# A change to a kernel

A Trainium2 kernel in Tile. Each change is traced through the code before it is run; then its result is given, and at the end why.

## The inputs

From the reference program:

~~~python
D_MODEL = 2048
BATCH = 1
SEQ = 256
DEPTH = 1
GRID_W = 64
CTX_LEN = 256
EPS = 1e-6
N_MOD = 6
GLA_HEADS = 4
GLA_DK = D_MODEL // 2
GLA_DV = D_MODEL
GLA_HK = GLA_DK // GLA_HEADS
GLA_HV = GLA_DV // GLA_HEADS
GLA_RANK = 16
GLA_NORMALIZER = 16.0
GLA_CHUNK = 64
SSD_DI = 2 * D_MODEL
SSD_HEADDIM = 64
SSD_HEADS = SSD_DI // SSD_HEADDIM
SSD_GROUPS = 8
SSD_HPG = SSD_HEADS // SSD_GROUPS
SSD_STATE = 128
SSD_CONV = 3
SSD_CHUNK = 128
SSD_CONV_CH = SSD_DI + 2 * SSD_GROUPS * SSD_STATE
PEER_HEADS = 8
PEER_NKEYS = 128
PEER_EXPERTS = PEER_NKEYS * PEER_NKEYS
PEER_DKEY = 256
PEER_TOPK = 16
PEER_BLOCK = 128
IN_SIZES = (GLA_DK, GLA_DK, GLA_DV, GLA_DV, GLA_RANK, GLA_RANK,
            SSD_DI, SSD_CONV_CH, SSD_HEADS, SSD_HEADS, 2 * D_MODEL)
IN_COLS = sum(IN_SIZES)
IN_SPLITS = [int(s) for s in np.cumsum(IN_SIZES)[:-1]]
kernel_name = 'hybrid_gla_ssd_peer_prefix_block'
_first_inputs = setup_inputs
_narrow_inputs = setup_inputs
~~~

The reference program's inputs, by name, type and shape:

~~~text
x: float32 [1, 256, 2048]
c: float32 [1, 2048]
ctx: float32 [1, 256, 2048]
c_ctx: float32 [2048]
w_ada: float32 [1, 2048, 12288]
b_ada: float32 [1, 12288]
norm1_w: float32 [1, 2048]
w_in: float32 [1, 2048, 20640]
b_gate: float32 [1, 4096]
w_lr2_f: float32 [1, 16, 1024]
b_lr_f: float32 [1, 1024]
w_lr2_b: float32 [1, 16, 1024]
b_lr_b: float32 [1, 1024]
gla_norm_w: float32 [1, 512]
w_gla_out: float32 [1, 2048, 2048]
conv_w: float32 [1, 3, 3, 6144]
conv_b: float32 [1, 6144]
a_log_f: float32 [1, 64]
a_log_b: float32 [1, 64]
dt_bias_f: float32 [1, 64]
dt_bias_b: float32 [1, 64]
d_skip: float32 [1, 64]
ssd_norm_w: float32 [1, 4096]
w_ssd_out: float32 [1, 4096, 2048]
w_o: float32 [1, 2048, 2048]
norm2_w: float32 [1, 2048]
peer_wq: float32 [1, 2048, 2048]
peer_keys: float32 [1, 8, 2, 128, 128]
peer_u: float32 [1, 16384, 2048]
peer_v: float32 [1, 16384, 2048]
final_norm_w: float32 [2048]
~~~

## The kernel

This version passes the check below. Parts that the changes do not touch are left out, as marked.

~~~python
from collections import deque
from contextlib import ExitStack
import numpy as np
import concourse.bass as bass
import concourse.tile as tile
from concourse import mybir
from concourse._compat import with_exitstack
F32 = mybir.dt.float32
F32R = mybir.dt.float32r
U32 = mybir.dt.uint32
AF = mybir.ActivationFunctionType
OP = mybir.AluOpType
AX = mybir.AxisListType
PSUM = bass.MemoryType.PSUM
DRAM = bass.MemoryType.DRAM
P = 128
D = 2048
T = 256
KT = D // P
EPS = 1e-6
NLE = "natural_log_exp_and_others"
BACK = 14
class Stream:
    def __init__(self, nc, pool, loads, splits):
        self.nc, self.pool, self.loads, self.splits = nc, pool, loads, splits
        self.plan, self.raw, self.done = [], {}, {}
        self.cur = self.nd = self.ns = 0
        self.limit = self.side = None
    def _load(self, i):
        if self.side and not self.plan[i][1]:
            t = self.side[0].tile([P, 1024], F32, name="raw0", tag="raw0", bufs=self.side[1])
        else:
            t = self.pool.tile([P, 1024], F32, name="raw", tag="raw", bufs=self.loads - self.splits)
        self.nc.sync.dma_start(t, self.plan[i][0])
        self.raw[i] = t
    def _split(self, i):
        t = self.raw.pop(i)
        if self.plan[i][1]:
            hi = self.pool.tile([P, 1024], F32R, name="hi", tag="hi", bufs=self.splits + 1)
            lo = self.pool.tile([P, 1024], F32R, name="lo", tag="lo", bufs=self.splits + 1)
            self.nc.scalar.activation(hi, t, AF.Copy)
            self.nc.vector.tensor_sub(lo, t, hi.bitcast(F32))
            self.done[i] = (hi, lo)
        else:
            self.done[i] = t
    def ahead(self):
        n = len(self.plan) if self.limit is None else self.limit
        while self.nd < min(n, self.cur + self.loads):
            self._load(self.nd)
            self.nd += 1
        while self.ns < min(n, self.cur + self.splits):
            self._split(self.ns)
            self.ns += 1
    def get(self):
        self.cur += 1
        self.ahead()
        return self.done.pop(self.cur - 1)
class Pairs(list):
    def __getitem__(self, at):
        p, k, tok = at
        return list.__getitem__(self, k // 2)[p, k % 2, tok]
@with_exitstack
def hybrid_block_kernel(ctx, tc, A, out, dbg):
    nc = tc.nc
    ctx.enter_context(tc.manual_schedule())
    mm_ = nc.tensor.matmul
    mark = dbg["mark"] if dbg else lambda s: None
    consts = ctx.enter_context(tc.tile_pool(name="consts", bufs=1))
    streams = ctx.enter_context(tc.tile_pool(name="streams", bufs=1))
    dram = ctx.enter_context(tc.tile_pool(name="dram", bufs=1, space=DRAM))
    psum = ctx.enter_context(tc.tile_pool(name="psum", bufs=1, space=PSUM))
    st = Stream(nc, streams, 7, 3)
    def mmbank(shape=(P, 512)):
        return psum.tile(list(shape), F32, name="mm", tag="mm", bufs=4)
    def scbank(shape=(P, 512)):
        return psum.tile(list(shape), F32, name="sc", tag="sc", bufs=3)
    def cload(name, shape):
        t = consts.tile(list(shape), F32, name=name)
        nc.gpsimd.dma_start(t, A[name])
        return t
    def f_chunks(arr, f):
        return [(arr[f, h], True) for h in range(arr.shape[1])]
    W = A["w_f"]
    Q0, K0, R0, Z0, X0, B0, C0, DT, LR, G0 = 0, 8, 16, 32, 64, 96, 104, 112, 113, 114
    RIDE, FILL = 2, 6
    units = [("k", 0, 0), ("k", 0, 1), ("q", 0, 0)]
    for hd in range(1, 4):
        units += [("k", hd, 0), ("k", hd, 1), ("q", hd, 0), ("r", hd - 1, 0), ("v", hd, 0)]
    gl = deque(("gl", i, 0) for i in range(16))
    units.append(("r", 3, 0))
    for g in range(8):
        units += [("xs", g, 0), gl.popleft(), ("xs", g, 1), ("C", g, 0), ("xs", g, 2), ("B", g, 0), ("xs", g, 3),
                  ("z", g, 0), ("z", g, 1)]
    units += list(gl)
    def ada_chunks(b):
        return [(A["w_ada"][b, i], False) for i in range(8)]
    def v_chunks(hd, q):
        return [(A["w_v"][hd, 2 * q + i], True) for i in range(2)]
    def unit_chunks(u):
        k, a, b = u
        first, n = {"k": (K0 + 2 * a + b, 1), "q": (Q0 + 2 * a, 2), "r": (R0 + 4 * a, 4), "xs": (X0 + 4 * a + b, 1),
                    "B": (B0 + a, 1), "C": (C0 + a, 1), "z": (Z0 + 4 * a + 2 * b, 2), "gl": (G0 + 2 * a, 2),
                    "v": (0, 0)}[k]
        if k == "v":
            return sum((v_chunks(a, q) for q in range(4)), [])
        return sum((f_chunks(W, first + i) for i in range(n)), [])
    START = []
    for c in range(5):
        for i in range(16):
            if c < 4:
                START.append(("ada", (c, 4 + c)[i // 8], i % 8))
            if c and i % 2:
                START.append(("pv", c - 1, i // 2))
        if c < 4:
            START.append(("h", c, 0))
    plan = []
    for k, a, b in START:
        if k == "ada":
            plan.append((A["w_ada"][a, b], False))
        elif k == "pv":
            if b % 4 == 0:
                plan.append(v_chunks(0, a)[b // 4])
            if b == 0 and a % 2 == 0:
                plan += [(W[LR, a // 2], True), (W[DT, a // 2], True)]
    st.limit = len(plan)
    ride = [(A["w_ada"][b, i], False) for b in range(8, 24) for i in range(8)]
    nt = 0
    for u in units:
        for c in unit_chunks(u):
            plan.append(c)
            nt += 1
            if nt % RIDE == 0 and len(ride) > FILL:
                plan.append(ride.pop(0))
    assert len(ride) == FILL
    for f in range(16):
        plan += f_chunks(A["w_ga"], f)
    for f in range(16):
        plan += f_chunks(A["w_so"], f)
    for f in range(16):
        plan += f_chunks(A["w_o"], f)
    plan += ride
    QORD = [(j, e, h) for h in range(2) for j in range(2) for e in range(2)]
    QORD += [(j, e, h) for j in range(2, 8) for e in range(2) for h in range(2)]
    plan += [(A["w_q"][2 * j + e, h], True) for j, e, h in QORD]
    NB = 32
    for b in range(NB + BACK):
        for i in range(4):
            if b < NB:
                plan += f_chunks(A["u"], 4 * b + i)
            if b >= BACK:
                plan += [(A["v"][b - BACK, 2 * i + j], True) for j in range(2)]
    st.plan = plan
    xpool = ctx.enter_context(tc.tile_pool(name="hpool", bufs=1))
    es_h = ExitStack()
    hpool = es_h.enter_context(tc.tile_pool(name="hh", bufs=1))
    Hhi = hpool.tile([P, KT, 512], F32R, name="Hhi")
    Hlo = hpool.tile([P, KT, 512], F32R, name="Hlo")
    es_w = ExitStack()
    es_x = ExitStack()
    xp = es_x.enter_context(tc.tile_pool(name="xp", bufs=1))
    xc = xp.tile([P, KT, 512], F32, name="xc")
    cc = cload("cc", [P, KT, 2])
    for i in range(4):
        nc.scalar.dma_start(xc[:, 4 * i:4 * i + 4], A["xc"][:, 4 * i:4 * i + 4])
    st.side = (xp, 8)
    st.ahead()
    jp = xp.tile([P, P], F32, name="jp")
    nc.gpsimd.iota(jp, pattern=[[1, P]], base=0, channel_multiplier=-1, allow_small_or_imprecise_dtypes=True)
    ident = consts.tile([P, P], F32, name="ident")
    nc.vector.tensor_scalar(ident, jp, 0.0, None, op0=OP.is_equal)
    ones = consts.tile([P, P], F32, name="ones")
    nc.vector.memset(ones, 1.0)
    ones512 = consts.tile([P, 256], F32, name="ones512")
    nc.vector.memset(ones512, 1.0)
    eps = consts.tile([P, 1], F32, name="eps")
    nc.vector.memset(eps, EPS)
    maskF = consts.tile([P, P], F32, name="maskF")
    nc.vector.tensor_scalar(maskF, jp, 0.0, None, op0=OP.is_ge)
    maskB = consts.tile([P, P], F32, name="maskB")
    nc.vector.tensor_scalar(maskB, jp, 0.0, None, op0=OP.is_le)
    selF = consts.tile([P, 2, P], U32, name="selF")
    selB = consts.tile([P, 2, P], U32, name="selB")
# ... lines 183 to 185 left out
    b_ada = cload("b_ada", [P, 96])
    nw1 = cload("nw1", [P, KT])
    nw2 = cload("nw2", [P, KT])
    nwf = cload("nwf", [P, KT])
    b_lr = cload("b_lr", [P, 2, 8])
    glanw = cload("glanw", [P, 4])
    convw = cload("convw", [P, 48, 9])
    convb = cload("convb", [P, 48])
    alog = cload("alog", [P, 1])
    dtb = cload("dtb", [P, 1])
    dskip = cload("dskip", [P, 32])
    ssdnw = cload("ssdnw", [P, 32])
    b_gate = cload("b_gate", [P, 32])
    mods = consts.tile([P, 2, 96], F32, name="mods")
    cS = consts.tile([P, KT, 32], F32, name="cS")
    nc.vector.memset(cS, 0.0)
    nc.scalar.activation(cS[:, :, 0:2], cc, AF.Silu)
    nc.scalar.preload_act_table_set(NLE)
    def ada_piece(i, ps):
        raw = st.get().rearrange("p (k h n) -> p k h n", k=2, h=2)
        for j in range(2):
            for h in range(2):
                g = 2 * j + h
                mm_(ps[32 * g:32 * g + 32, :], cS[:, 2 * i + j, :], raw[:, j, h, :], start=i == 0, stop=i == 7,
                    tile_position=(0, 32 * g), skip_group_check=True)
    def ada_out(b, ps):
        sb = xpool.tile([P, 256], F32, name="adasb", tag="adasb", bufs=2)
        nc.scalar.activation(sb, ps, AF.Copy)
        yield
        yield
        p2 = scbank((P, 2, P))
        for t in range(2):
            nc.tensor.transpose(p2[:, t], sb[:, t * P:(t + 1) * P], ident)
        yield
        for h in range(2):
            dst = mods[:, :, 4 * b + 2 * h:4 * b + 2 * h + 2]
            nc.vector.tensor_reduce(dst.rearrange("p m t -> p t m"),
                                    p2.rearrange("p t (j h m) -> p h t m j", j=2, h=2)[:, h, :, 0:2, :],
                                    axis=AX.X, op=OP.add)
            nc.vector.tensor_add(dst, dst, b_ada[:, None, 4 * b + 2 * h:4 * b + 2 * h + 2].to_broadcast([P, 2, 2]))
        yield
    s1 = xp.tile([P, 2, KT], F32, name="s1")
    rs1 = xp.tile([P, 512], F32, name="rs1")
    def norm1():
        pst = scbank()
        for i in range(KT):
            sq = xp.tile([P, 512], F32, name="sq1", tag="sq1", bufs=2)
            nc.scalar.activation(sq, xc[:, i], AF.Square)
            mm_(pst, ones, sq, start=i == 0, stop=i == KT - 1)
            if i % 4 == 3:
                yield
        nc.scalar.activation(rs1, pst, AF.Ln, bias=eps, scale=1.0 / D)
        nc.scalar.activation(rs1, rs1, AF.Exp, scale=-0.5)
        for c in range(4):
# ... lines 240 to 242 left out
    def h_quad(c):
        q = slice(4 * c, 4 * c + 4)
        nc.vector.scalar_tensor_tensor(s1[:, :, q], mods[:, :, 16 + 4 * c:20 + 4 * c], 1.0,
                                       nw1[:, None, q].to_broadcast([P, 2, 4]), op0=OP.add, op1=OP.mult)
        for k in range(4 * c, 4 * c + 4):
            for m in range(2):
                s = slice(256 * m, 256 * m + 256)
                nc.vector.tensor_scalar(xc[:, k, s], xc[:, k, s], s1[:, m, k:k + 1], mods[:, m, k:k + 1],
                                        op0=OP.mult, op1=OP.add)
            nc.scalar.activation(Hhi[:, k], xc[:, k], AF.Copy)
            nc.vector.tensor_sub(Hlo[:, k], xc[:, k], Hhi[:, k].bitcast(F32))
    def mm3(ps, W2, h0, n, hi, lo, tok, start, stop):
        Whi, Wlo = (w.rearrange("p (k f) -> p k f", f=P) for w in W2)
        for j in range(n):
            k = h0 + j
            mm_(ps, Whi[:, j, :], hi[:, k, tok], start=start and j == 0, stop=False)
            mm_(ps, Whi[:, j, :], lo[:, k, tok], start=False, stop=False)
            mm_(ps, Wlo[:, j, :], hi[:, k, tok], start=False, stop=stop and j == n - 1)
    def v_part(pv, W2, k, j):
        Whi, Wlo = W2
        for tb in range(4):
            tok = slice(P * tb, P * tb + P)
            mm_(pv[tb], Hhi[:, k, tok], Whi[:, j, :], start=k == 0, stop=False)
            mm_(pv[tb], Hhi[:, k, tok], Wlo[:, j, :], start=False, stop=False)
            mm_(pv[tb], Hlo[:, k, tok], Whi[:, j, :], start=False, stop=k == KT - 1)
    def v_weights():
        return [w.rearrange("p (k f) -> p k f", k=2) for w in st.get()]
    bg, later = [], []
    ticks = 0
    ride_n, ride_ps = 0, None
    def step():
        todo = later[:]
        later.clear()
        for g in list(bg):
            if next(g, "end") == "end":
                bg.remove(g)
        for f in todo:
            f()
    def tick(riding=True):
        nonlocal ticks
        step()
        ticks += 1
        if riding and ticks % RIDE == 0 and ride_n < 128 - FILL:
            ride_piece()
    def ride_piece():
        nonlocal ride_n, ride_ps
        b, i = divmod(ride_n, 8)
        if i == 0:
            ride_ps = adb[:, b % 2]
        ada_piece(i, ride_ps)
        if i == 7:
            bg.insert(0, ada_out(8 + b, ride_ps))
        ride_n += 1
    def drain():
        while bg or later:
            step()
    XT, CT = slice(0, 256), slice(0, 512)
    adb = psum.tile([P, 2, 256], F32, name="ad")
    pv0 = [mmbank() for _ in range(4)]
    n1 = norm1()
    plr = pdt = None
    for k, a, b in START:
        if k == "ada":
            if b == 0:
                ps = adb[:, a // 4]
            ada_piece(b, ps)
            if b == 7:
                bg.append(ada_out(a, ps))
            elif b % 2:
                step()
            if a in (0, 4) and b % 2 == 0:
                next(n1, None)
        elif k == "h":
# ... lines 316 to 320 left out
        else:
            if b % 4 == 0:
                wv = v_weights()
            if b == 0:
                if a == 0:
                    plr, pdt = scbank(), scbank()
                if a % 2 == 0:
                    wl, wd = st.get(), st.get()
            if b % 2 == 0:
                v_part(pv0, wv, 4 * a + b // 2, b // 2 % 2)
            else:
                kt = 4 * a + b // 2
                for w2, pp in ((wl, plr), (wd, pdt)):
                    Whi, Wlo = (w.rearrange("p (k f) -> p k f", f=P)[:, kt % 8] for w in w2)
                    mm_(pp, Whi, Hhi[:, kt, CT], start=kt == 0, stop=False)
                    mm_(pp, Whi, Hlo[:, kt, CT], start=False, stop=False)
                    mm_(pp, Wlo, Hhi[:, kt, CT], start=False, stop=kt == KT - 1)
            if a == 3:
                step()
    es_x.close()
    wk = es_w.enter_context(tc.tile_pool(name="wk", bufs=1, reuse_waits="tile"))
    st.limit = st.side = None
    st.ahead()
    SZ = {"s1": 256, "s2": 512, "s4": 1024}
    NBUF = {"s1": 10, "s2": 22, "s4": 5}
    def wt(tag, shape, dtype=F32):
        assert int(np.prod(shape[1:])) <= SZ[tag]
        return wk.tile(list(shape), dtype, name=tag, tag=tag, bufs=NBUF[tag])
    lrS = wk.tile([32, 512], F32, name="lrS")
    nc.vector.tensor_copy(lrS, plr[0:32, :])
    o_d = dram.tile([P, KT, T], F32, name="o_d")
    y_d = dram.tile([P, 32, T], F32, name="y_d")
    g_d = dram.tile([P, 32, T], F32, name="g_d")
    cum_d = dram.tile([P, T], F32, name="cum_d")
    dec_d = dram.tile([P, 1], F32, name="dec_d")
    x1_d = dram.tile([P, KT, T], F32, name="x1_d")
    S = 1.0 / 16.0
    Df = wk.tile([P, 2, P], F32, name="Df")
    Db = wk.tile([P, 2, P], F32, name="Db")
# ... lines 360 to 362 left out
    def v_evac(hd, pv):
        Vt[hd] = []
        for tb in range(4):
            t = wt("s2", [P, 512])
            if tb % 2:
                nc.vector.tensor_copy(t, pv[tb])
            else:
                nc.scalar.activation(t, pv[tb], AF.Copy)
            Vt[hd].append(t)
    def decay(hd):
        w2 = wt("s2", [32, 2, 256])
        nc.gpsimd.dma_start(w2, A["w2"][:, hd])
        Bt[hd] = [wt("s4", [P, 2, 512]) for _ in range(2)]
        yield
        def one(d, k):
            pl = scbank()
            mm_(pl, w2[:, d, k * P:(k + 1) * P], lrS, start=True, stop=True)
            bias = b_lr[:, d, 2 * hd + k:2 * hd + k + 1]
            B = Bt[hd][d]
            yield
            ab, mn = wt("s2", [P, 512]), wt("s2", [P, 512])
            nc.scalar.activation(ab, pl, AF.Abs, bias=bias)
            nc.vector.tensor_scalar(mn, pl, bias, 0.0, op0=OP.add, op1=OP.min)
            nc.scalar.activation(ab, ab, AF.Exp, scale=-1.0)
            nc.scalar.activation(ab, ab, AF.Ln, bias=1.0)
            yield
            nc.vector.tensor_sub(mn, mn, ab)
            for n in range(2):
                s = slice(n * P, n * P + P) if d == 0 else slice(n * P + P - 1, n * P - 1 if n else None, -1)
                nc.vector.tensor_tensor_scan(B[:, k, s], ones512[:, :P], mn[:, s], 0.0, op0=OP.mult, op1=OP.add)
            if d == 0:
                o, s, z = slice(510, 255, -1), slice(511, 256, -1), 511
            else:
                o, s, z = slice(257, 512), slice(256, 511), 256
            nc.vector.tensor_tensor_scan(B[:, k, o], ones512[:, :255], mn[:, s], 0.0, op0=OP.mult, op1=OP.add)
            nc.vector.memset(B[:, k, z:z + 1], 0.0)
            yield
        jobs = [one(d, k) for d in range(2) for k in range(2)]
        live = []
        while jobs or live:
            if jobs:
                live.append(jobs.pop(0))
            live = [j for j in live if next(j, "end") != "end"]
            yield
    def gla(hd):
        K, Q, V = Kt[hd], Qt[hd], Vt[hd]
        P1 = scbank((P, 4, P))
        E = []
        def exps(d):
            B = Bt[hd][d]
# ... lines 413 to 423 left out
            for k in range(2):
                for n in range(2):
                    s = slice(n * P, n * P + P)
                    nc.scalar.activation(qd[:, k, s], B[:, k, s], AF.Exp, bias=sm[:, k, n:n + 1], scale=S)
                    nc.scalar.activation(kd[:, k, s], B[:, k, s], AF.Exp, bias=sm[:, k, 2 + n:3 + n], scale=-S)
            nc.scalar.activation(sm[:, :, 5:6], sm[:, :, 4:5], AF.Exp)
# ... lines 430 to 432 left out
        def prods(d):
            sm, qd, kd, qe, kc, ko, qc = E[d]
            sn, sf = slice(d * P, d * P + P), slice((1 - d) * P, (1 - d) * P + P)
            nc.vector.tensor_mul(qe, qe, Q)
            nc.vector.tensor_mul(kc, kc, K[:, :, 256:512])
            nc.vector.tensor_mul(qd, qd, Q)
            nc.vector.tensor_mul(kd, kd, K[:, :, 0:256])
            nc.vector.tensor_mul(ko, ko, K[:, :, sn])
            for k in range(2):
                nc.vector.tensor_scalar(qc[:, k], qe[:, k, sf], sm[:, k, 5:6], None, op0=OP.mult)
        def diag(d):
            qd, kd = E[d][1:3]
            for n in range(2):
                s = slice(n * P, n * P + P)
                for k in range(2):
                    mm_(P1[:, 2 * d + n], kd[:, k, s], qd[:, k, s], start=k == 0, stop=k == 1)
# ... lines 449 to 487 left out
        O = [wt("s2", [P, 2, 256]) for _ in range(2)]
        q2 = [wt("s2", [P, 2, 256]) for _ in range(2)]
        def part(h, po):
            for e in range(2):
                dv = slice((2 * h + e) * P, (2 * h + e) * P + P)
                for tb in range(4):
                    mm_(po[:, e], V[tb][:, dv], (Am if tb < 2 else Ac)[:, tb % 2], start=tb == 0, stop=tb == 3)
# ... lines 495 to 511 left out
        nc.scalar.activation(rs, pm, AF.Ln, bias=eps, scale=1.0 / 512)
# ... lines 513 to 521 left out
    ended = set()
    def gla_all():
        nxt = decay(0)
        for hd in range(4):
            yield from nxt
            while hd not in Vt or hd not in Qt:
                yield
            nxt = decay(hd + 1) if hd < 3 else iter(())
            for n, _ in enumerate(gla(hd)):
                if n >= 9:
                    next(nxt, None)
                yield
            ended.add(("gla", hd))
    tm = wk.tile([P, 8, P], F32, name="tm")
    decB = wk.tile([P, P], F32, name="decB")
    rows = (slice(0, 64), slice(64, 128))
    def dt_stage(pd):
        na = consts.tile([P, 1], F32, name="na")
# ... lines 540 to 542 left out
        nc.scalar.activation(u, pd, AF.Abs, bias=dtb)
# ... lines 544 to 612 left out
    def hb(row):
        return row[:, :, None].to_broadcast([P, 8, 64])
    def ssd(g):
# ... lines 616 to 618 left out
        def load_cum(i):
            t = wt("s4", [P, 2, 2, 256])
            h0 = 8 * g + 2 * i
            src = cum_d.rearrange("(d h) t -> d h t", d=2)[:, h0:h0 + 2, :]
            for d in range(2):
                nc.gpsimd.dma_start(t[:, d], src[None, d].to_broadcast([P, 2, 256]))
            return t
        def turn(tb):
            px = scbank()
            for f in range(4):
                nc.tensor.transpose(px[:, f * P:f * P + P], X[f][:, tb * P:tb * P + P], ident)
            return px
        def wide(t, px, row, eng):
            if eng is nc.vector:
                nc.vector.tensor_mul(v8(t), v8(px), hb(row))
            else:
                for h in range(8):
                    nc.scalar.activation(t[:, 64 * h:64 * h + 64], px[:, 64 * h:64 * h + 64], AF.Copy, scale=row[:, h:h + 1])
# ... lines 637 to 673 left out
        def seg(i):
            cu = cus[i]
            E = wt("s4", [P, 2, 2, 256])
            for d in range(2):
                for h in range(2):
                    r = 64 * d + 8 * g + 2 * i + h
                    for n in range(2):
                        s = slice(n * P, n * P + P)
                        nc.scalar.activation(E[:, d, h, s], cu[:, d, h, s], AF.Relu, bias=tm[:, 6 + n, r:r + 1], scale=-1.0)
            nc.scalar.activation(E, E, AF.Exp, scale=-1.0)
            nc.scalar.activation(cu, cu, AF.Exp)
            Es.append(E)
# ... lines 686 to 709 left out
        Y = wt("s4", [P, 4, 256])
        def weigh_(i):
            cu, E = cus[i], Es[i]
            c4 = cu.rearrange("p d h t -> p (d h) t")
            nc.vector.tensor_mul(c4, c4, C[:, None, :].to_broadcast([P, 4, 256]))
            for d in range(2):
                nc.vector.tensor_mul(E[:, d], E[:, d],
                                     cbm[d].rearrange("p n i -> p (n i)")[:, None, :].to_broadcast([P, 2, 256]))
# ... lines 718 to 733 left out
        def evac(i):
            f = 4 * g + i
            nc.vector.scalar_tensor_tensor(Y[:, i], X[i][:, 0:256], dskip[:, f:f + 1], ys[i], op0=OP.mult, op1=OP.add)
            nc.vector.tensor_mul(Y[:, i], Y[:, i], Z[i // 2][:, i % 2])
        for n in range(2):
# ... lines 739 to 743 left out
        for i in range(5):
            if i < 4:
                outs(i)
            if i < 2:
                cus.append(load_cum(i + 2))
            if i < 3:
                weigh_(i + 1)
            if i:
                evac(i - 1)
            if i < 2:
                seg(i + 2)
            if i < 4:
                yield
                yield
        q2 = wt("s4", [P, 4, 256])
        nc.scalar.activation(q2, Y, AF.Square)
        nc.gpsimd.tensor_tensor(q2[:, 0:2], q2[:, 0:2], q2[:, 2:4], op=OP.add)
        nc.gpsimd.tensor_tensor(q2[:, 0], q2[:, 0], q2[:, 1], op=OP.add)
        yield
        yield
        pm = scbank((P, 256))
        mm_(pm, ones, q2[:, 0], start=True, stop=True)
        yield
        rs = wt("s1", [P, 256])
        nc.scalar.activation(rs, pm, AF.Ln, bias=eps, scale=1.0 / 512)
        nc.scalar.activation(rs, rs, AF.Exp, scale=-0.5)
        yield
        for i in range(4):
            f = 4 * g + i
            nc.vector.scalar_tensor_tensor(Y[:, i], Y[:, i], ssdnw[:, f:f + 1], rs, op0=OP.mult, op1=OP.mult)
        nc.gpsimd.dma_start(y_d[:, 4 * g:4 * g + 4], Y)
        ended.add(("ssd", g))
        yield
    v_evac(0, pv0)
    bg += [dt_stage(pdt), gla_all()]
    def ftile(ps, tok):
        for h in range(2):
            mm3(ps, st.get(), 8 * h, 8, Hhi, Hlo, tok, h == 0, h == 1)
            tick()
    def pair():
        ps = mmbank((P, 2, 256))
        for e in range(2):
            ftile(ps[:, e], XT)
        return ps
    def wait(what):
        while what not in ended:
            step()
    def silu_group(g):
        for h in range(2):
            t = wt("s2", [P, 2, 256])
            nc.scalar.activation(t, Zt[g][h], AF.Silu)
            Zt[g][h] = t
        for o in Xt[g] + [Bm[g], Ct[g]]:
            nc.scalar.activation(o, o, AF.Silu)
        nc.scalar.preload_act_table_set(NLE)
        bg.append(ssd(g))
    def k_out(a, b, ps):
        nc.scalar.activation(Kt[a][:, b], ps, AF.Copy)
    def q_out(a, ps):
        Qt[a] = wt("s2", [P, 2, 256])
        nc.scalar.activation(Qt[a], ps, AF.Copy, scale=S)
    def r_out(a, pr):
        Rt[a] = []
        for ps in pr:
            t = wt("s2", [P, 2, 256])
            nc.scalar.activation(t, ps, AF.Silu)
            Rt[a].append(t)
        nc.scalar.preload_act_table_set(NLE)
    def gl_out(a, ps):
        t = op.tile([P, 2, 256], F32, name="mt", tag="mt", bufs=2) if op else wt("s2", [P, 2, 256])
        for e in range(2):
            nc.scalar.activation(t[:, e], ps[:, e], AF.Identity, bias=b_gate[:, 2 * a + e:2 * a + e + 1])
        nc.gpsimd.dma_start(g_d[:, 2 * a:2 * a + 2], t)
    es_o = ExitStack()
    op = None
    ohi, olo, yhi, ylo = [], [], [], []
    def split_in(pool, src, n, hi, lo):
        for i in range(n // 4):
            t = op.tile([P, 4, T], F32, name="yr", tag="yr", bufs=2)
            nc.gpsimd.dma_start(t, src[:, 4 * i:4 * i + 4])
            if i % 2 == 0:
                hi.append(pool.tile([P, 8, T], F32R, name="yh", tag="yh", bufs=n // 8))
                lo.append(pool.tile([P, 8, T], F32R, name="yl", tag="yl", bufs=n // 8))
            s = slice(4 * (i % 2), 4 * (i % 2) + 4)
            yield
            nc.scalar.activation(hi[-1][:, s], t, AF.Copy)
            nc.vector.tensor_sub(lo[-1][:, s], t, hi[-1][:, s].bitcast(F32))
    def open_out():
        nonlocal op
        es_w.close()
        op = es_o.enter_context(tc.tile_pool(name="op", bufs=1, side="right", reuse_waits="tile"))
        bg.append(split_in(op, o_d, 16, ohi, olo))
    for u in units:
        kind, a, b = u
        if op is None and ("ssd", 7) in ended and not later:
            open_out()
        mark(f"{kind}{a}")
        if kind == "k":
            if b == 0:
                Kt[a] = wt("s4", [P, 2, 512])
            ps = mmbank()
            ftile(ps, CT)
            later.append(lambda a=a, b=b, ps=ps: k_out(a, b, ps))
        elif kind == "q":
            ps = pair()
            later.append(lambda a=a, ps=ps: q_out(a, ps))
        elif kind == "v":
            pv = [mmbank() for _ in range(4)]
# ... lines 852 to 858 left out
        elif kind == "r":
            pr = [pair(), pair()]
            later.append(lambda a=a, pr=pr: r_out(a, pr))
        elif kind in ("xs", "B", "C"):
            nx = 1 if kind == "C" else 2
# ... lines 864 to 874 left out
        elif kind == "z":
            Zt.setdefault(a, []).append(pair())
            if b == 1:
                if a:
                    wait(("ssd", a - 1))
                later.append(lambda a=a: silu_group(a))
        elif kind == "gl":
            ps = pair()
            later.append(lambda a=a, ps=ps: gl_out(a, ps))
    drain()
    if op is None:
        open_out()
        drain()
    es_h.close()
    es_m = ExitStack()
    mp = es_m.enter_context(tc.tile_pool(name="mp", bufs=1, reuse_waits="tile"))
    Ma, Mhi = [], Pairs()
    Mlo = mp.tile([P, KT, T], F32R, name="Mlo")
    es_y = ExitStack()
    yp = es_y.enter_context(tc.tile_pool(name="yp", bufs=1, reuse_waits="tile"))
    def gate(i):
        t = op.tile([P, 2, 256], F32, name="gt", tag="gt", bufs=3)
        nc.gpsimd.dma_start(t, g_d[:, 2 * i:2 * i + 2])
        nc.scalar.activation(t, t, AF.Sigmoid)
        return t
    def oproj(ps, hi, lo):
        n = len(hi)
        for h in range(n):
            mm3(ps, st.get(), 0, 8, hi[h], lo[h], slice(0, 256), h == 0, h == n - 1)
    mark('A')
    ysplit = split_in(yp, y_d, 32, yhi, ylo)
    G = [gate(0), gate(1)]
    for i in range(8):
        ps = mmbank((P, 2, 256))
# ... lines 909 to 913 left out
        t = mp.tile([P, 2, T], F32, name="ma", tag="mx", bufs=8)
# ... lines 915 to 918 left out
    for i in range(8):
        ps = mmbank((P, 2, 256))
# ... lines 921 to 924 left out
        t = op.tile([P, 2, 256], F32, name="mt", tag="mt", bufs=2)
# ... lines 926 to 928 left out
        h = mp.tile([P, 2, T], F32R, name="Mhi", tag="mx", bufs=8)
        nc.scalar.activation(h, t, AF.Copy)
        nc.vector.tensor_sub(Mlo[:, s], t, h.bitcast(F32))
        Mhi.append(h)
    es_y.close()
    mark('wo')
    es_o2 = ExitStack()
    x1p = es_o2.enter_context(tc.tile_pool(name="x1p", bufs=1, side="right", reuse_waits="tile"))
    x1 = x1p.tile([P, KT, T], F32, name="x1")
    nc.gpsimd.dma_start(x1, A["xc"][:, :, 0:256])
    pst = scbank((P, 256))
    prev = None
    sc2 = x1p.tile([P, KT], F32, name="sc2")
    nc.vector.scalar_tensor_tensor(sc2, mods[:, 0, 64:80], 1.0, nw2, op0=OP.add, op1=OP.mult)
    def stats(s2, i):
        if i and i < 7:
            nc.gpsimd.tensor_tensor(acc, acc, s2, op=OP.add)
        if i >= 6:
            for e in range(2):
                mm_(pst, ones, (acc if i == 6 else s2)[:, e], start=i == 6 and e == 0, stop=i == 7 and e == 1)
    for i in range(8):
        ps = mmbank((P, 2, 256))
        for e in range(2):
            for h in range(2):
                mm3(ps[:, e], st.get(), 8 * h, 8, Mhi, Mlo, slice(0, 256), h == 0, h == 1)
        if prev:
            stats(*prev)
        for e in range(2):
            k = 2 * i + e
            nc.vector.scalar_tensor_tensor(x1[:, k], ps[:, e], mods[:, 0, 32 + k:33 + k], x1[:, k], op0=OP.mult, op1=OP.add)
        s = slice(2 * i, 2 * i + 2)
        nc.gpsimd.dma_start(x1_d[:, s], x1[:, s])
        s2 = x1p.tile([P, 2, 256], F32, name="x1q", tag="x1q", bufs=3)
        if i == 0:
            acc = s2
        nc.scalar.activation(s2, x1[:, s], AF.Square)
        for k in (2 * i, 2 * i + 1):
            nc.vector.tensor_scalar(x1[:, k], x1[:, k], sc2[:, k:k + 1], None, op0=OP.mult)
        prev = (s2, i)
    stats(*prev)
    for _ in range(FILL):
        ride_piece()
    rs2 = x1p.tile([P, 256], F32, name="rs2")
    nc.scalar.activation(rs2, pst, AF.Ln, bias=eps, scale=1.0 / D)
    nc.scalar.activation(rs2, rs2, AF.Exp, scale=-0.5)
    es_m.close()
    h2p = ctx.enter_context(tc.tile_pool(name="h2p", bufs=1, side="left", reuse_waits="tile"))
    h2hi = h2p.tile([P, KT, T], F32R, name="h2hi")
    h2lo = h2p.tile([P, KT, T], F32R, name="h2lo")
    for k in range(KT):
        eng = nc.gpsimd if k % 3 == 2 else nc.vector
        eng.tensor_tensor(x1[:, k], x1[:, k], rs2, op=OP.mult)
    for k in range(KT):
        sh = mods[:, 0, 48 + k:49 + k]
        nc.scalar.activation(h2hi[:, k], x1[:, k], AF.Identity, bias=sh)
        nc.vector.scalar_tensor_tensor(h2lo[:, k], x1[:, k], sh, h2hi[:, k].bitcast(F32), op0=OP.add, op1=OP.subtract)
    es_o2.close()
    es_o.close()
    ACT_ = {}
    ap_ = ctx.enter_context(tc.tile_pool(name="acts", bufs=1, reuse_waits="tile"))
    es_k = ExitStack()
    kp = es_k.enter_context(tc.tile_pool(name="kp", bufs=1, reuse_waits="tile"))
    keys = [kp.tile([P, 8, P], F32, name="keys", tag="cand", bufs=2) for _ in range(2)]
    for i in range(2):
        nc.gpsimd.dma_start(keys[i], A["keys"][:, 8 * i:8 * i + 8])
    iota = kp.tile([P, P], F32, name="iota")
    nc.gpsimd.iota(iota, pattern=[[1, P]], base=0, channel_multiplier=0, allow_small_or_imprecise_dtypes=True)
    sv = [kp.tile([P, 16, 16], F32, name=f"sv{t}") for t in range(2)]
    si = [kp.tile([P, 16, 16], F32, name=f"si{t}") for t in range(2)]
    pT = kp.tile([P, 3, 256], F32, name="pT")
    G_d = dram.tile([NB, P, 16, 4, 16], F32, name="G_d")
    TOP = bass.MemoryType
    def top16(rows):
        n = rows[0][2].shape[-1]
        s2 = [kp.tile([P, 256], F32, name="s2", tag="s2", bufs=2) for _ in rows]
# ... lines 1004 to 1013 left out
    def scores(i, ps):
        q = kp.tile([P, 2, 256], F32, name="qs", tag="o1", bufs=3)
# ... lines 1016 to 1022 left out
        sS = kp.tile([P, 2, 2, P], F32, name="sS", tag="o2", bufs=3)
        nc.scalar.activation(sS, pc, AF.Copy)
        yield
        for t in range(2):
            ix = kp.tile([P, 2, 16], U32, name="ix", tag="ix", bufs=2)
# ... lines 1028 to 1030 left out
    def pairs(t):
        v4 = sv[t].rearrange("p (h two) k -> p h two k", two=2)
        i4 = si[t].rearrange("p (h two) k -> p h two k", two=2)
        cv = kp.tile([P, 8, 16], F32, name="cv", tag="cv", bufs=1)
        ci = kp.tile([P, 8, 16], U32, name="ci", tag="ci", bufs=1)
        cands = []
        for h in range(0, 8, 4):
            cand = kp.tile([P, 4, 16, 16], F32, name="cand", tag="cand", bufs=2)
            nc.gpsimd.tensor_tensor(cand, v4[:, h:h + 4, 0, :, None].to_broadcast([P, 4, 16, 16]),
                                    v4[:, h:h + 4, 1, None, :].to_broadcast([P, 4, 16, 16]), op=OP.add)
            cands.append(cand)
        for _ in range(2):
# ... lines 1043 to 1047 left out
        tok = kp.tile([P, 3, 8, 16], F32, name="tok", tag="tok", bufs=1)
        eqs = []
        def total():
            eq, w, h = eqs.pop(0)
            nc.vector.tensor_reduce(tok[:, w, h:h + 4], eq, axis=AX.X, op=OP.add)
        for w in range(2):
            cu = kp.tile([P, 8, 16], U32, name="cu", tag="cu", bufs=2)
            cf = kp.tile([P, 8, 16], F32, name="cf", tag="cf", bufs=2)
# ... lines 1056 to 1060 left out
            for h in range(0, 8, 4):
                eq = kp.tile([P, 4, 16, 16], F32, name="eq", tag="cand", bufs=2)
                nc.vector.tensor_tensor(eq, cf[:, h:h + 4, :, None].to_broadcast([P, 4, 16, 16]),
                                        iota[:, None, None, 0:16].to_broadcast([P, 4, 16, 16]), op=OP.is_equal)
                nc.gpsimd.tensor_tensor(eq, eq, i4[:, h:h + 4, w, None, :].to_broadcast([P, 4, 16, 16]), op=OP.mult)
                yield
                if eqs:
# ... lines 1068 to 1074 left out
        sm = kp.tile([P, 8], F32, name="sm", tag="sm", bufs=2)
        nc.vector.tensor_reduce(sm, gt, axis=AX.X, op=OP.add)
        nc.vector.reciprocal(sm, sm)
        nc.vector.tensor_mul(gt, gt, sm[:, :, None].to_broadcast([P, 8, 16]))
# ... lines 1079 to 1084 left out
    def gates(t):
        built, done = [], []
        def mul(q, o1, o2, Gs, c):
            pg = scbank((P, 4, P))
            for j in range(4):
                mm_(pg[:, j], o1[:, j], o2[:, j], start=True, stop=True)
            done.append((pg, q, Gs, c))
        def ev(pg, q, Gs, c):
            nc.scalar.activation(Gs[:, :, 4 * q:4 * q + 4].rearrange("p i t -> p t i"), pg, AF.Copy)
            if q == 3:
                nc.gpsimd.dma_start(G_d.rearrange("b p c i t -> p b c (i t)")[:, :, c, :],
                                    Gs.rearrange("p (b i) t -> p b (i t)", b=NB))
        for c in range(8 * t, 8 * t + 8):
            Gs = kp.tile([P, P, 16], F32, name="Gs", tag="Gs", bufs=2)
            for q in range(4):
# ... lines 1100 to 1105 left out
                o1 = kp.tile([P, 4, P], F32, name="o1", tag="o1", bufs=3)
                o2 = kp.tile([P, 4, P], F32, name="o2", tag="o2", bufs=3)
                for j in range(4):
                    n = 16 * c + 4 * q + j
                    nc.vector.tensor_scalar(o1[:, j], iota, pT[:, 0, n:n + 1], pT[:, 2, n:n + 1], op0=OP.is_equal, op1=OP.mult)
                    if j < 2:
                        nc.gpsimd.tensor_scalar(o2[:, j], iota, pT[:, 1, n:n + 1], None, op0=OP.is_equal)
                n = 16 * c + 4 * q + 2
                nc.vector.tensor_tensor(o2[:, 2:4], iota[:, None, :].to_broadcast([P, 2, P]),
                                        pT[:, 1, n:n + 2, None].to_broadcast([P, 2, P]), op=OP.is_equal)
                built.append((q, o1, o2, Gs, c))
        while built or done:
            yield
            while done:
# ... lines 1120 to 1122 left out
    def route():
        for t in range(2):
            yield from pairs(t)
            yield from gates(t)
    pq = {}
    for j, e, h in QORD:
        if j < 2:
            pq.setdefault((j, e), mmbank((P, 256)) if h == 0 else None)
        elif e == 0 and h == 0:
            t = mmbank((P, 2, 256))
            pq[j, 0], pq[j, 1] = t[:, 0], t[:, 1]
        mm3(pq[j, e], st.get(), 8 * h, 8, h2hi, h2lo, slice(0, 256), h == 0, h == 1)
        tick()
        if e == 1 and h == 1:
            bg.append(scores(j, [pq[j, 0], pq[j, 1]]))
    bg_route = route()
    started = False
    def u_tile(b, i):
# ... lines 1141 to 1143 left out
        ps = u_tile.ps
        for h in range(2):
            mm3(ps[:, i % 2], st.get(), 8 * h, 8, h2hi, h2lo, slice(0, 256), h == 0, h == 1)
            if not started and not bg:
                bg.append(bg_route)
                started = True
            tick()
        if i == 0:
            ACT_[b] = ap_.tile([P, 4, 256], F32, name="act", tag="act", bufs=BACK + 2)
# ... lines 1153 to 1160 left out
    vp = ctx.enter_context(tc.tile_pool(name="vp", bufs=1, reuse_waits="tile"))
    yacc = vp.tile([P, KT, T], F32, name="yacc")
    def gload(b):
        t = vp.tile([P, 16, 4, 16], F32, name="Gb", tag="Gb", bufs=2)
        nc.gpsimd.dma_start(t, G_d[b])
        return t
    def weigh(b, gb):
        a = ACT_.pop(b)
        hi = vp.tile([P, 4, 256], F32R, name="ph", tag="ph", bufs=2)
        lo = vp.tile([P, 4, 256], F32R, name="pl", tag="pl", bufs=2)
        nc.vector.tensor_mul(a.rearrange("p i (c t) -> p i c t", t=16), a.rearrange("p i (c t) -> p i c t", t=16),
                             gb.rearrange("p c i t -> p i c t"))
        nc.scalar.activation(hi, a, AF.Copy)
        nc.vector.tensor_sub(lo, a, hi.bitcast(F32))
        return hi, lo
    mark('V')
    pst = scbank((P, 256))
    prev = acc = None
    xs = []
    def xload():
        for i in range(4):
            t = ap_.tile([P, 4, T], F32, name="x1b", tag="act", bufs=BACK + 2)
            nc.gpsimd.dma_start(t, x1_d[:, 4 * i:4 * i + 4])
            xs.append(t)
    def gated(i):
        for k in (2 * i, 2 * i + 1):
            nc.vector.scalar_tensor_tensor(yacc[:, k], yacc[:, k], mods[:, 0, 80 + k:81 + k], xs[k // 4][:, k % 4], op0=OP.mult, op1=OP.add)
    def fin(dp, ps):
        for e in range(2):
            k = 2 * dp + e
            nc.vector.scalar_tensor_tensor(yacc[:, k], ps[:, e], mods[:, 0, 80 + k:81 + k], yacc[:, k], op0=OP.mult, op1=OP.add)
        q = vp.tile([P, 2, 256], F32, name="q3", tag="q3", bufs=3)
        nc.scalar.activation(q, yacc[:, 2 * dp:2 * dp + 2], AF.Square)
        for k in (2 * dp, 2 * dp + 1):
            nc.vector.tensor_scalar(yacc[:, k], yacc[:, k], nwf[:, k:k + 1], None, op0=OP.mult)
        return q, dp
    def fsum(q, dp):
        nonlocal acc
        if dp == 0:
            acc = q
        elif dp < 7:
            nc.gpsimd.tensor_tensor(acc, acc, q, op=OP.add)
        if dp >= 6:
            for e in range(2):
                mm_(pst, ones, (acc if dp == 6 else q)[:, e], start=dp == 6 and e == 0, stop=dp == 7 and e == 1)
    gb = gload(0)
    pw = weigh(0, gb)
    gb = gload(1)
    for b in range(NB):
        if b == NB - 4:
            xload()
        for i in range(4):
            if b + BACK < NB:
                u_tile(b + BACK, i)
            if i == 1 and b + 1 < NB:
                nxt = weigh(b + 1, gb)
                if b + 2 < NB:
                    gb = gload(b + 2)
            for j in range(2):
                dp = 2 * i + j
                Whi, Wlo = (w.rearrange("p (k f) -> p k f", k=4) for w in st.get())
                ps = mmbank((P, 2, 256))
                for e in range(2):
# ... lines 1224 to 1228 left out
                if prev:
                    fsum(*prev)
                dst = yacc[:, 2 * dp:2 * dp + 2]
                if b == 0:
                    nc.vector.tensor_copy(dst, ps)
                elif b < NB - 1:
                    nc.vector.tensor_add(dst, dst, ps)
                else:
                    prev = fin(dp, ps)
                if b == NB - 2:
                    gated(dp)
        pw = nxt
    fsum(*prev)
    mark('end')
    nc.scalar.preload_act_table_set(NLE)
    rs3 = vp.tile([P, 2, 256], F32, name="rs3", tag="q3", bufs=3)[:, 0]
    nc.scalar.activation(rs3, pst, AF.Ln, bias=eps, scale=1.0 / D)
    nc.scalar.activation(rs3, rs3, AF.Exp, scale=-0.5)
    for k in range(0, KT, 2):
        s = slice(k, k + 2)
        eng = nc.gpsimd if k in (6, 12) else nc.vector
        eng.tensor_tensor(yacc[:, s], yacc[:, s], rs3[:, None, :].to_broadcast([P, 2, 256]), op=OP.mult)
        nc.sync.dma_start(out[:, s], yacc[:, s])
def _layouts(I):
    f = lambda a: np.ascontiguousarray(a)
    L = {}
    cols = lambda v: f(np.asarray(v).reshape(-1, P).T)
    L["xc"] = f(np.concatenate([I["x"][0].T, I["ctx"][0].T], axis=1).reshape(KT, P, 512).transpose(1, 0, 2))
    L["cc"] = f(np.stack([I["c"][0], I["c_ctx"]], axis=-1).reshape(KT, P, 2).transpose(1, 0, 2))
    L["w_ada"] = f(I["w_ada"][0].reshape(8, 2, P, 24, 512).transpose(3, 0, 2, 1, 4)).reshape(24, 8, P, 1024)
    L["b_ada"] = cols(I["b_ada"][0])
# ... lines 1260 to 1263 left out
    def ftiles(w):
        n = w.shape[1] // P
        return f(w.reshape(-1, 8, P, n, P).transpose(3, 0, 2, 1, 4)).reshape(n, -1, P, 1024)
    w = I["w_in"][0]
    e = np.cumsum([0, 1024, 1024, 2048, 2048, 16, 16, 4096, 6144, 64, 64, 4096])
# ... lines 1269 to 1284 left out
    L["v"] = f(I["peer_v"][0].reshape(P, 32, 4, 8, 256).transpose(1, 3, 0, 2, 4)).reshape(32, 8, P, 1024)
    return L
def kernel(**inputs):
    import concourse.bacc as _bacc
# ... lines 1289 to 1292 left out
    for k, a in lay.items():
        arrays[f"in_{k}_dram"] = a
        aps[k] = nc.dram_tensor(f"in_{k}_dram", a.shape, mybir.dt.from_np(a.dtype), kind="ExternalInput").ap()
    out = nc.dram_tensor("out_0_dram", (P, KT, T), F32, kind="ExternalOutput").ap()
# ... lines 1297 to 1299 left out
    o = r.results[0]["out_0_dram"]
    return np.ascontiguousarray(o.transpose(2, 1, 0).reshape(1, T, D))
~~~

## The check

Each version is built for the chip and then run in the instruction-level simulator with its race detector on. The run must end, and the outputs must be finite and agree with the reference within bounds. A version can fail by a data race, a semaphore race, a deadlock, NaN or inf, wrong values, a read of memory that it has not written, or a refusal by the build. The simulator fills memory that was never written with NaN and refuses most reads of bytes that still belong to an earlier tile. Tile gives a tile its slot at its first write; tiles of one tag take their slots in the order in which the code first writes them, while other ready work may be reordered; a deadlock over slots is found when the kernel is built. The race detector takes semaphore waits and drains, with what follows from them, as order. Queue order serves between TensorE's matmuls and transposes, except in the row-tile case below; on another engine it does not order a compute instruction's write after an earlier compute instruction's read, whatever the distance. It also counts as data races, when nothing orders them, two engines on one PSUM bank and 32-partition quadrant, reads included; two matmuls from different row tiles of one tiling mode into one bank and quadrant; and two Pool instructions in which different Q7 cores both read or both write the same 16 partitions, the cores being counted from each operand's start partition. A wait on an engine's compute instruction covers its earlier compute instructions. Most reads of SBUF or PSUM bytes last written under another tensor's name are refused, padding included.

## Change 1, to the kernel above

~~~diff
--- before.py
+++ after.py
@@ -69,7 +69,7 @@
     streams = ctx.enter_context(tc.tile_pool(name="streams", bufs=1))
     dram = ctx.enter_context(tc.tile_pool(name="dram", bufs=1, space=DRAM))
     psum = ctx.enter_context(tc.tile_pool(name="psum", bufs=1, space=PSUM))
-    st = Stream(nc, streams, 7, 3)
+    st = Stream(nc, streams, 8, 2)
     def mmbank(shape=(P, 512)):
         return psum.tile(list(shape), F32, name="mm", tag="mm", bufs=4)
     def scbank(shape=(P, 512)):
@@ -835,7 +835,7 @@
         bg.append(split_in(op, o_d, 16, ohi, olo))
     for u in units:
         kind, a, b = u
-        if op is None and ("ssd", 7) in ended and not later:
+        if op is None and ("ssd", 7) in ended:
             open_out()
         mark(f"{kind}{a}")
         if kind == "k":
~~~

### Trace

1. Hunk 1: `Stream(nc, streams, 7, 3)` becomes `8, 2`. Tag `raw` goes from 4 to 6 slots; `hi` and `lo` go from 4 to 3 each; loads run 8 ahead, splits 2 ahead. Hunk 2: `and not later` is dropped before `open_out()`, so pool `wk` may close and `op` may open with a queued lambda in `later`.

2. Space. `raw`, `hi` and `lo` tiles are each 1024 x 4 = 4096 bytes per partition. Before: 4 + 4 + 4 = 12 tiles. After: 6 + 3 + 3 = 12 tiles. The sum is unchanged.

3. Raw slots. At `cur = c` the steady state loads chunk c+7, which needs the slot of chunk c+1. The same `ahead()` splits chunk c+1. For an unsplit ride chunk the slot frees when its own matmuls run, and chunks c+2 to c+6 already have slots, so PE can get there. With `raw0` (8 slots) chunk c+7 waits on the reads of chunk c-1, which the same `get()` hands out. These loads sit on the sync queue and close no cycle here.

4. Do three `hi` slots suffice in START? Two split chunks are held long: `wl, wd = st.get(), st.get()` runs at even `a`, and they are read at every odd `b` up to a+1, b=7. That leaves one slot for V weights. Hi order: v00, LR0, DT0, v01, v10, v11, v20, LR1, DT1, v21, v30, v31.

5. Split timing: `while self.ns < min(n, self.cur + self.splits)` with splits=2 splits chunk j inside the `get()` that returns chunk j-2.
 First trips: v01 follows ada i8, i9 of c=1, so its split is issued at the get of i8. v00 was last read at pv(0,2), after i5. Its slot is free in program order.
 Middle: v20 is issued at the get of i0 of c=3. v11 was last read at pv(1,6), and LR0 and DT0 at pv(1,7), so v20, LR1 and DT1 all find slots. v21 follows i9, is issued at i8, and v20 was last read at pv(2,2). v30 follows i15, is issued at i14, and v21 was last read at pv(2,6), after i13. These close.

6. Last trip. c=4 has no ada chunks, so v30 and v31 are the last two START chunks, N-2 and N-1, with `st.limit` = N. Chunk N-1 is split when cur = N-2, in the get returning N-3, which is ada i15 of c=3. Holders at that point are LR1, DT1 and v30. LR1 and DT1 are read until pv(3,7); v30 is read at pv(3,0) and pv(3,2). No `hi` or `lo` slot is free, so `nc.scalar.activation(hi, t, AF.Copy)` for v31 must wait for matmuls that read v30.

7. Can those matmuls run? `v_part(pv0, wv, 4 * a + b // 2, ...)` reads `Hhi[:, 12]` at pv(3,0) and `Hhi[:, 13]` at pv(3,2). They are written in `h_quad(3)` by `nc.scalar.activation(Hhi[:, k], xc[:, k], AF.Copy)`. The START entry ("h", 3, 0) comes after i15 and pv(2,7), so that activation is traced after v31's split. The call is in left-out lines, but no earlier entry can serve: its shift `mods[:, m, 12..15]` comes from ada blocks 3 and 7, and block 7's last piece is i15 itself. The Trainium skill states that the ScalarE queue is strict FIFO. The kernel is under `tc.manual_schedule()`, so the written order per engine is taken as kept. The cycle: v31's split on ScalarE waits for v30's reads on PE; these wait for Hhi 12 and 13 on ScalarE, behind the split.

8. Does the old setting escape this? With 4 slots and 3 ahead, v31 is split at the get of i14, and takes the slot that v21 left after pv(2,6), beside LR1, DT1 and v30. It needs no Hhi 12. That agrees with the passing version.

9. Hunk 2. In the gl tail each unit appends a `gl_out` lambda, so the old test was not met there; the new one can be once ssd 7 ends. The queued `gl_out` looks at `op` when called, so it takes an `mt` tile from `op` and not one from the closed `wk`. Its input is a PSUM bank. `("ssd", 7)` needs all earlier groups, and gla's `o_d` writes belong to the earlier units; parts of `gla` are left out. Nothing printed fails here.

10. Ranking: the START cycle comes first and does not depend on timing, since all three slots are held by tiles whose last reads lie beyond `h_quad(3)`. The only escape would be a scheduler that moves `h_quad(3)` ahead of the blocked split, which manual order speaks against. The forecast is a deadlock over the `hi`/`lo` slots, probably found at build.

Verdict before the run: it deadlocks (chance of passing: 6 in 100).

### Result

The version deadlocked.

~~~text
DeadlockException: Deadlock detected!
Tile hi_969 (needed by I-971, InstActivation from kernel.py::41) is waiting for a slot of tag 'hi' (without tag= or offset=, a tile's tag is its name) of pool 'streams' (bufs=3); all of that tag's slots are held by hi_802, hi_812, hi_961.
Tile raw_1099 (needed by I-1100, InstDMACopy from kernel.py::34) is waiting for a slot of tag 'raw' (without tag= or offset=, a tile's tag is its name) of pool 'streams' (bufs=6); all of that tag's slots are held by raw_1089, raw_1091, raw_1093, raw_1095, raw_1097, raw_910.
If the tiles on a line above must be live at the same time, raise bufs= for their tag or give some of them another tag.
  line 1297, in kernel: with tile.TileContext(nc) as tc:
~~~

## Trying a fix

Step 6 of the trace found this fault. `hi_969`, wanted by `I-971` in `_split`, is v31's; `hi_802`, `hi_812` and `hi_961` fill the three slots as LR1, DT1 and v30. The `raw_1099` line lists a load stuck further on. Hunk 1's `8, 2` set it off.

~~~diff
--- before.py
+++ after.py
@@ -123,5 +123,5 @@
             if b == 0 and a % 2 == 0:
                 plan += [(W[LR, a // 2], True), (W[DT, a // 2], True)]
-    st.limit = len(plan)
+    st.limit = len(plan) - 1
     ride = [(A["w_ada"][b, i], False) for b in range(8, 24) for i in range(8)]
     nt = 0
@@ -320,4 +320,6 @@
             h_quad(a)
         else:
+            if (a, b) == (3, 4):
+                st.limit += 1
             if b % 4 == 0:
                 wv = v_weights()
~~~

The last START chunk is now loaded and split inside its own get at pv(3,4), after `h_quad(3)` and v30's last reads at pv(3,2), so one `hi` and one `lo` slot come free without later ScalarE work. Earlier chunks keep 8 and 2, and the space total stays at 12 tiles. That load starts later, which affects no value. The risks are hunk 2's earlier `open_out()` and a long-held weight in a left-out line; neither has run yet. Chance of passing: 77 in 100.

The patched version passed the check.

The run confirms that the patch cures the build's deadlock; the patched version was not run on a chip. Both hunks stay. What it gives up is reading ahead for v31: its load and split now come in its own `get()`. A cap on `self.ns` alone in `ahead()` should keep the early load; that was not run. That `h_quad(3)` comes before pv(3,4) can now be read from the code: the patch prints the call `h_quad(a)` just above the `else:`, in the branch for "h", and START has ("h", 3, 0) before the entries of pv(3).

## Why change 1 failed

The deciding rule is the builder's slot rule: a tile waits for a slot until a holder's last use is over. The message names the waiting tile and its three holders. Under `tc.manual_schedule()` each engine keeps its written order, so when the last use of every holder needs later work of the waiting engine, no slot ever comes free. Before the change, `bufs=self.splits + 1` gave four slots, and the last split of START took the one that a finished V chunk had left.

On a chip. The build stops while the instructions are being ordered, so no program exists and nothing reaches a chip.

The trace in hindsight. The forecast was right. Step 6 decided it, with step 7 closing the cycle. One detail in step 7 is false: "its shift `mods[:, m, 12..15]` comes from ada blocks 3 and 7". By `4 * b + 2 * h`, block 3 fills columns 12 to 15, the shift. Block 7 fills columns 28 to 31, which feed the scale `s1`. The conclusion holds, because `h_quad(3)` needs both. The `h_quad(3)` call stood in lines left out of the kernel, and the context of the patch has since shown it where step 7 put it. Step 7 also took the written order as kept, and the message agrees with that. Step 9 could not be tested by the first run, which stopped at the build. The patched version keeps `open_out()` without `not later` and passed, which agrees with step 9, though no run tested that hunk alone.

To carry over. When a change trades load depth against split depth over a fixed buffer total, count the tiles of each tag that are still held at each split, above all at the end of a phase, where the interleaved chunks run out. Then check whether the work that frees a slot needs something that stands, in its engine's manual order, behind the instruction that waits for the slot.
